# A change to a kernel

A Trainium2 kernel in Tile. Each change is traced through the code before it is run; then its result is given, and at the end why.

## The inputs

From the reference program:

~~~python
D_MODEL = 2048
BATCH = 1
SEQ = 256
DEPTH = 1
RMS_EPS = 1e-6
RWKV_WIDTH = D_MODEL // 2
RWKV_HEAD = 64
RWKV_HEADS = RWKV_WIDTH // RWKV_HEAD
DECAY_RANK = 64
AAA_RANK = 64
GATE_RANK = 160
RWKV_GN_EPS = 64e-5
S5_WIDTH = D_MODEL // 2
S5_GROUP = 16
S5_GROUPS = S5_WIDTH // S5_GROUP
S5_STATE = 64
DT_MIN = 1e-3
DT_MAX = 1e-1
N_GROUPS = 4
EXPERTS_PER_GROUP = 8
N_EXPERTS = N_GROUPS * EXPERTS_PER_GROUP
TOP_K_INNER = 2
D_EXPERT = D_MODEL // 4
RWKV_SPLITS = [RWKV_WIDTH, 2 * RWKV_WIDTH, 3 * RWKV_WIDTH, 3 * RWKV_WIDTH + DECAY_RANK, 3 * RWKV_WIDTH + DECAY_RANK + AAA_RANK]
RWKV_COLS = 3 * RWKV_WIDTH + DECAY_RANK + AAA_RANK + GATE_RANK
IN_SPLITS = [RWKV_COLS, RWKV_COLS + S5_WIDTH, RWKV_COLS + S5_WIDTH + D_MODEL]
IN_COLS = RWKV_COLS + S5_WIDTH + 2 * D_MODEL
kernel_name = "hybrid_rwkv7_s5_hmoe_block"
~~~

The reference program's inputs, by name, type and shape:

~~~text
x: float32 [1, 256, 2048]
norm_mix_g: float32 [1, 2048]
w_in: float32 [1, 2048, 8480]
rwkv_mu: float32 [1, 3360]
rwkv_w0: float32 [1, 1024]
rwkv_w_up: float32 [1, 64, 1024]
rwkv_a0: float32 [1, 1024]
rwkv_a_up: float32 [1, 64, 1024]
rwkv_g_up: float32 [1, 160, 1024]
rwkv_k_k: float32 [1, 1024]
rwkv_k_a: float32 [1, 1024]
rwkv_r_k: float32 [1, 16, 64]
rwkv_ln_w: float32 [1, 1024]
rwkv_ln_b: float32 [1, 1024]
rwkv_w_out: float32 [1, 1024, 2048]
s5_lam_re: float32 [1, 64, 64]
s5_lam_im: float32 [1, 64, 64]
s5_log_step: float32 [1, 64]
s5_b_re: float32 [1, 64, 64, 16]
s5_b_im: float32 [1, 64, 64, 16]
s5_c_re: float32 [1, 64, 16, 64]
s5_c_im: float32 [1, 64, 16, 64]
s5_d: float32 [1, 1024]
s5_w_glu_v: float32 [1, 1024, 2048]
s5_w_glu_g: float32 [1, 1024, 2048]
w_out: float32 [1, 2048, 2048]
norm_ffn_g: float32 [1, 2048]
router_group_w: float32 [1, 2048, 4]
router_group_b: float32 [1, 4]
router_expert_w: float32 [1, 2048, 32]
router_expert_b: float32 [1, 32]
moe_w_gate: float32 [1, 32, 2048, 512]
moe_w_up: float32 [1, 32, 2048, 512]
moe_w_down: float32 [1, 32, 512, 2048]
norm_final_g: float32 [2048]
~~~

## The kernel

This version passes the check below. Parts that the changes do not touch are left out, as marked.

~~~python
import math
from contextlib import ExitStack
import concourse.bass as bass
import concourse.tile as tile
from concourse import mybir
from concourse.masks import make_identity
from concourse._compat import with_exitstack
F32 = mybir.dt.float32
F32R = mybir.dt.float32r
I32 = mybir.dt.int32
AF = mybir.ActivationFunctionType
OP = mybir.AluOpType
AX = mybir.AxisListType
# ... lines 14 to 16 left out
D = 2048
W = 1024
NE = 32
# ... lines 20 to 28 left out
for _n, _w in (("mixg", 16), ("ffng", 16), ("mu", 27), ("w0", 8), ("a0", 8), ("kk", 8), ("ka", 8),
# ... lines 30 to 33 left out
class Timeline:
# ... lines 35 to 38 left out
    def _cells(self, ap):
# ... lines 40 to 42 left out
        ext = sum(st * (k - 1) for st, k in ap.ap[1:])
# ... lines 44 to 52 left out
    def run(self, eng, cost, outs, ins, after=0.0, own=0.0):
# ... lines 54 to 76 left out
class Paced:
    def __init__(self, eng, kind, tl):
        self._e, self._k, self._tl = eng, kind, tl
        self.after = 0.0
    def __getattr__(self, name):
        f = getattr(self._e, name)
        def g(*a, **k):
            aps = [x for x in a if hasattr(x, "tensor")]
            outs = [k[n] for n in ("out", "accum_out") if k.get(n) is not None]
            if not (a and "out" in k):
                outs.append(aps.pop(0)) if "out" not in k else None
            ins = aps + [x for n, x in k.items() if n not in ("out", "accum_out") and hasattr(x, "tensor")]
# ... lines 89 to 104 left out
            else:
                fast = name in ("tensor_scalar", "tensor_copy", "memset")
                c = 0.07 + n * (0.52e-3 if fast else 6.3e-3 if name == "reciprocal" else 1.04e-3)
# ... lines 108 to 112 left out
        return g
_BLOCKS = (["u%d" % j for j in range(8)] + ["lora", "xg"] + [c + str(j) for c in "rkv" for j in range(8)] +
           ["ga%d" % j for j in range(16)] + ["gb%d" % j for j in range(16)])
@with_exitstack
def hybrid_block(ctx: ExitStack, tc: tile.TileContext, x, win, win32, par, lora, gup, sb, sc, wglu, wro, wout,
                 rw, rb, mg, mu_, md, fing, out):
    nc = tc.nc
    ctx.enter_context(tc.manual_schedule())
    cp = ctx.enter_context(tc.tile_pool(name="cp", bufs=1))
    ar = ctx.enter_context(tc.tile_pool(name="ar", bufs=1))
    psA = ctx.enter_context(ExitStack())
    pm = psA.enter_context(tc.tile_pool(name="pm", bufs=1, space=PSUM))
    sf = psA.enter_context(tc.tile_pool(name="sf", bufs=1))
    sw = psA.enter_context(tc.tile_pool(name="sw", bufs=1))
# ... lines 127 to 133 stand in the diff
            DBG(nc, name, ap, shape)
    def slot(name, dtype=F32):
        cnt[0] += 1
        live[0] += 1
        assert live[0] <= NA, name
        dbg("alloc", f"{name}_{cnt[0]}", None)
        return ar.tile([128, 2048], dtype, tag="a", bufs=NA, name=f"{name}_{cnt[0]}")
    def half(name, dtype=F32):
        cnt[0] += 1
        return ar.tile([128, 1024], dtype, tag="b", bufs=NB + 1, name=f"{name}_{cnt[0]}")
    def free(n=1):
        live[0] -= n
    def room(n):
        return live[0] + n <= NA
    def stile(shape, tag, bufs=2, dtype=F32):
        cnt[0] += 1
        return pools[0].tile(shape, dtype, tag=tag, bufs=bufs, name=f"{tag}_{cnt[0]}")
# ... lines 151 to 153 left out
                                                       (nc.gpsimd, "pool")))
    halves = []
    rkv = lambda hf: ["%s%d" % (c, 4 * hf + j) for c in "rkv" for j in range(4)]
    blocks = lambda c, n: ["%s%d" % (c, j) for j in range(n)]
    r0, r1, gb_ = rkv(0), rkv(1), blocks("gb", 16)
    ORDER = (["u0", "u1", "lora"] + r0[:4] + ["u2"] + r0[4:8] + ["u3"] + r0[8:] + ["u4", "xg", "w32", "u5"] +
             gb_[:5] + ["u6"] + gb_[5:10] + ["u7"] + gb_[10:] + r1 + blocks("ga", 16) + blocks("glu", 16) + blocks("ro", 8))
    for n in ORDER:
        if n == "w32":
            halves.append((win32, 512))
            continue
        w = wglu[int(n[3:])] if n[:3] == "glu" else wro[int(n[2:])] if n[:2] == "ro" else win[_BLOCKS.index(n)]
        halves += [(w[:, 0:1024], 1024), (w[:, 1024:2048], 1024)]
    for n in range(4):
# ... lines 168 to 196 stand in the diff
        def __init__(self):
            self.pos = self.nd = self.nh = 0
            self.raw, self.hi, self.lo = {}, {}, {}
            self.there, self.free, self.end = [], [], {}
        def load(self, upto):
            while self.nd < min(upto, len(halves)):
                src, w = halves[self.nd]
                t = half("wr")
                d = t[:, :w] if len(src.shape) == 2 else t.rearrange("p (k c) -> p k c", k=2)
                nc.sync.dma_start(d, src)
                self.raw[self.nd] = t
                clk["dma"] = max(clk["dma"], self.free[self.nd - NB] if self.nd >= NB else 8.0) + 1.5
                self.there.append(clk["dma"] + 2.0)
                self.nd += 1
        def make(self, n, tag):
            w = halves[n][1]
            t = sw.tile([128, 1024], F32R, tag=tag, bufs=NW + 1, name=f"{tag}{n}")
# ... lines 214 to 216 left out
        def next(self):
            i = self.pos
            self.end[i - 1] = clk["pe"]
            while self.nh < min(i + NW + 1, len(halves)):
                n = self.nh
                self.load(n + NB)
                raw = self.raw.pop(n)
                act.after = dve.after = max(self.end.get(n - NW - 1, 0.0), self.there[n])
                t, w = self.make(n, "wh")
                act.copy(t[:, :w], raw[:, :w])
                self.hi[n] = t
                t, w = self.make(n, "wl")
                dve.tensor_tensor(t[:, :w], raw[:, :w], self.hi[n].bitcast(F32)[:, :w], op=OP.subtract)
                act.after = dve.after = 0.0
                self.lo[n] = t
                self.free.append(clk["dve"])
                self.nh += 1
            self.pos += 1
            return self.hi.pop(i), self.lo.pop(i)
    def split(hi, lo, src):
        act.copy(hi, src)
        dve.tensor_tensor(lo, src, hi.bitcast(F32), op=OP.subtract)
    hv = Halves()
    def mm3(ps, w, a, start, stop):
        for i, (x_, y_) in enumerate(((0, 0), (0, 1), (1, 0))):
            pe.matmul(ps, lhsT=w[x_], rhs=a[y_], start=start and i == 0, stop=stop and i == 2)
    xt = [slot("x") for _ in range(2)]
    for i in range(2):
        nc.sync.dma_start(xt[i], x[i * 128:(i + 1) * 128, :])
    hv.load(NB - 1)
    prm = cp.tile([128, NPC], F32, name="prm")
# ... lines 248 to 250 left out
    ident = cp.tile([128, 128], F32, name="ident")
    make_identity(nc, ident)
    jp = half("jp")[:, :128]
    pool.iota(jp, pattern=[[1, 128]], base=0, channel_multiplier=-1, allow_small_or_imprecise_dtypes=True)
    iot = cp.tile([128, T], F32, name="iot")
    pool.iota(iot, pattern=[[1, T]], base=0, channel_multiplier=0, allow_small_or_imprecise_dtypes=True)
    mask = cp.tile([128, 2, 128], F32, name="mask")
    dve.tensor_scalar(mask[:, 0], jp, 0.0, None, op0=OP.is_gt)
    dve.tensor_scalar(mask[:, 1], jp, 0.0, None, op0=OP.is_ge)
    bones = cp.tile([128, 128], F32, name="bones")
# ... lines 261 to 263 left out
    bmean = cp.tile([128, 128], F32, name="bmean")
    dve.tensor_scalar(bmean, bones, 1.0 / 64, None, op0=OP.mult)
    hsel = cp.tile([128, 4, 8], F32, name="hsel")
# ... lines 267 to 270 left out
    hsel_t = cp.tile([8, 4, 128], F32, name="hsel_t")
    cst = cp.tile([128, 8], F32, name="cst")
    for i, v in enumerate((RMS_EPS, GN_EPS, MAGIC, math.pi / 2, 1.0)):
        dve.memset(cst[:, i:i + 1], v)
    c_rms, c_gn, c_magic, c_hpi = (cst[:, i:i + 1] for i in range(4))
    dvd = cp.tile([128, 64], F32, name="dvd")
    om_mu = dvd[:, 0:27]
    dve.tensor_scalar(om_mu, P("mu", 0, 27), -1.0, 1.0, op0=OP.mult, op1=OP.add)
    om_ka = dvd[:, 32:40]
    dve.tensor_scalar(om_ka, P("ka", 0, 8), -1.0, 1.0, op0=OP.mult, op1=OP.add)
    def pmm():
        cnt[0] += 1
        return pm.tile([128, 512], F32, tag="mm", bufs=2, name=f"mm_{cnt[0]}")
    def ps5():
        cnt[0] += 1
        return pm.tile([128, 512], F32, tag="s5", bufs=3, name=f"s5_{cnt[0]}")
    def psd():
        cnt[0] += 1
        return pm.tile([128, 512], F32, tag="sd", bufs=3, name=f"sd_{cnt[0]}")
    hT = [[slot("hT", F32R) for _ in range(2)] for _ in range(2)]
    def hk(k):
        return [t[k // 8][:, (k % 8) * 256:(k % 8 + 1) * 256] for t in hT]
    ps = psd()
    for b in range(4):
        pe.transpose(ps[:8, b * 128:(b + 1) * 128], hsel[:, b], ident)
    dve.tensor_copy(hsel_t.rearrange("p a b -> p (a b)"), ps[:8])
    def rstd(ss, eps_ap, scale):
        r = stile([128, 1], "rs", 4)
        act.activation(r, ss, AF.Sqrt, bias=eps_ap, scale=scale)
        dve.reciprocal(r, r)
        return r
    xs, rr = [], []
    for i in range(2):
        sq = slot("sq")
        ss = stile([128, 1], "ss", 4)
        act.activation(sq, xt[i], AF.Square, accum_out=ss)
        xs.append(sq)
        rr.append(ss)
    for i in range(2):
        r = rstd(rr[i], c_rms, 1.0 / D)
        for g in range(4):
            cs = slice(g * 512, (g + 1) * 512)
            dve.tensor_scalar(xs[i][:, cs], xt[i][:, cs], r, None, op0=OP.mult)
    hr = slot("hr")
    for g in range(4):
        for i in range(2):
            ps = psd()
            for j in range(4):
                pe.transpose(ps[:, j * 128:(j + 1) * 128], xs[i][:, (4 * g + j) * 128:(4 * g + j + 1) * 128], ident)
# ... lines 320 to 325 left out
            split(hi, lo, w_)
    del xt, xs, hr
    free(5)
    done = set()
    def proj(ncol=128):
        ps = pmm()
        if ncol == 32:
            w = hv.next()
# ... lines 334 to 339 left out
        yield from block([hk(k) for k in range(16)], ps)
# ... lines 341 to 346 left out
    def block(acts, ps):
        n = len(acts)
        for k in range(n):
            if k % 8 == 0:
                w = hv.next()
# ... lines 352 to 356 left out
    def s5():
        Cc = slot("Cc")
        nc.gpsimd.dma_start(Cc, sc)
        c = {n: stile([128, 32], "c5" + n, 1) for n in
             ("step", "re", "th", "rho", "fh", "fl", "f", "t0", "t1", "t2", "cs", "sn", "kr", "ki")}
# ... lines 362 to 368 left out
        dve.tensor_scalar(n_, c["th"], 1.0 / TWO_PI, MAGIC, op0=OP.mult, op1=OP.add)
        dve.tensor_scalar(n_, n_, MAGIC, None, op0=OP.subtract)
        P1, P2, P3 = 6.28125, 0.0019350051879882812, 3.0199159819567e-07
        r_ = c["t1"]
        dve.scalar_tensor_tensor(r_, n_, -P1, c["th"], op0=OP.mult, op1=OP.add)
        dve.scalar_tensor_tensor(r_, n_, -P2, r_, op0=OP.mult, op1=OP.add)
        dve.scalar_tensor_tensor(r_, n_, -P3, r_, op0=OP.mult, op1=OP.add)
# ... lines 376 to 379 left out
        act.activation(c["cs"], c["t2"], AF.Sin, bias=c_hpi, scale=-1.0)
        dve.tensor_mul(c["cs"], c["cs"], c["rho"])
        dve.tensor_scalar(c["cs"], c["cs"], 1.0, None, op0=OP.subtract)
# ... lines 383 to 386 left out
        dve.reciprocal(c["t0"], c["t0"])
        yield 0
        dve.tensor_mul(c["kr"], c["cs"], lre)
# ... lines 390 to 393 left out
        dve.tensor_mul(c["t2"], c["cs"], lim)
        dve.tensor_sub(c["ki"], c["ki"], c["t2"])
        dve.tensor_mul(c["ki"], c["ki"], c["t0"])
        dve.tensor_scalar(c["f"], r_, 1.0 / TWO_PI, None, op0=OP.mult)
        dve.tensor_scalar(c["fh"], c["f"], MAGIC / 65536, None, op0=OP.add)
        dve.tensor_scalar(c["fh"], c["fh"], MAGIC / 65536, None, op0=OP.subtract)
# ... lines 400 to 402 left out
        CR, tmp = slot("CR"), slot("ctmp")
# ... lines 404 to 418 left out
        dve.scalar_tensor_tensor(CINv, CINv, -1.0, tv, op0=OP.mult, op1=OP.subtract)
        free(2)
        yield 0
        ring, vring = slot("ring"), slot("vring")
# ... lines 423 to 427 left out
        def tables(q):
            E = ring[:, q % 3 * 512:q % 3 * 512 + 512].rearrange("p (a t) -> p a t", a=2)
            act.activation(E[:, 0], iot, AF.Copy, scale=c["fh"][:, q:q + 1])
            act.activation(E[:, 1], iot, AF.Identity, scale=c["f"][:, q:q + 1], bias=c_magic)
            yield E
            dve.scalar_tensor_tensor(E[:, 0], E[:, 1], MAGIC, E[:, 0], op0=OP.subtract, op1=OP.subtract)
            dve.scalar_tensor_tensor(E[:, 0], iot, c["fl"][:, q:q + 1], E[:, 0], op0=OP.mult, op1=OP.subtract)
            yield
            act.activation(E[:, 1], E[:, 0], AF.Identity, bias=c_magic)
# ... lines 437 to 478 left out
        prods, yps = {}, {}
# ... lines 480 to 524 left out
    def rwkv(hf):
# ... lines 526 to 563 left out
            dve.scalar_tensor_tensor(blk(k1, b), blk(k_, b), col("kk", b), pw[:, T:], op0=OP.mult, op1=OP.mult)
# ... lines 565 to 580 left out
        act.activation(PP, IP, AF.Exp, scale=-C0)
        yield 0
        act.activation(IP, IP, AF.Exp, scale=C0)
        sfac = stile([128, 4], "sfac")
        act.activation(sfac, fac, AF.Exp, scale=-C0)
        act.activation(mid, mid, AF.Exp, scale=C0)
        yield 0
        for b in B4:
            act.activation(blk(k2, b), blk(a_, b), AF.Identity, scale=col("ka", b),
                           bias=om_ka[:, 4 * hf + b:4 * hf + b + 1])
# ... lines 591 to 613 left out
        for i, (src, c) in enumerate(((v_, 0), (v_, 1), (BK[:, :1024], 0), (BK[:, 1024:], 0))):
# ... lines 615 to 636 left out
        def scores(dst, c, which, mk):
            pss = [psd(), psd()]
            for x, (b, ki, a) in enumerate(which):
                for hp in range(2):
                    pr = slice(64 * hp, 64 * hp + 64)
# ... lines 642 to 651 left out
        def upto(dst, c):
# ... lines 653 to 662 left out
        for bb in range(4):
            pr = slice(32 * bb, 32 * bb + 32)
# ... lines 665 to 692 left out
        for c in range(2):
# ... lines 694 to 697 left out
            R = slot("R")
            yield from upto(R, c)
            if c:
                free()
# ... lines 702 to 704 left out
            for h in range(8):
                pe.matmul(Gp[:, 64 * h:64 * h + 64], lhsT=KA[:, (h % 2 * 4 + h // 2) * 128:(h % 2 * 4 + h // 2 + 1) * 128], rhs=VT[c][:, 64 * h:64 * h + 64],
                          start=(h == 0), stop=False, skip_group_check=True)
            if c:
                for b in B4:
                    pe.matmul(Gp[:, 128 * b:128 * b + 128], lhsT=ar4[:, 2 * b + c, 0], rhs=Sb[:, b],
                              start=False, stop=False, skip_group_check=True)
            pool.memset(U, 0.0)
            Up = psd()
            for bb in range(4):
                pr = slice(32 * bb, 32 * bb + 32)
                act.copy(Gs[pr], Gp[pr])
                yield Gs[pr]
                for h in range(8):
                    pe.matmul(Up[pr, 64 * h:64 * h + 64], lhsT=TL[pr, m_of(h)], rhs=Gs[pr, 64 * h:64 * h + 64],
                              start=(h == 0), stop=True, skip_group_check=True)
                act.copy(U[pr], Up[pr])
                yield U[pr]
                if bb < 3:
                    pn = slice(32 * bb + 32, 32 * bb + 64)
                    for h in range(8):
                        pe.matmul(Gp[pn, 64 * h:64 * h + 64], lhsT=mat(AB, h)[:, pn],
                                  rhs=U[:, 64 * h:64 * h + 64], start=False, stop=True, skip_group_check=True)
            if c == 0:
                Sp = psd()
                for h in range(8):
                    o = Sp[64 * (h % 2):64 * (h % 2) + 64, 64 * (h // 2):64 * (h // 2) + 64]
                    hs = slice(64 * h, 64 * h + 64)
                    pe.matmul(o, lhsT=BT[:, hs], rhs=U[:, hs], start=True, stop=False)
                    pe.matmul(o, lhsT=KT[:, hs], rhs=VT[0][:, hs], start=False, stop=True)
                for hp in range(2):
                    pr = slice(64 * hp, 64 * hp + 64)
                    dve.tensor_mul(Sb[pr, :, pr], Sp[pr, 0:256].rearrange("p (b i) -> p b i", b=4),
                                   sfac[pr, :, None].to_broadcast([64, 4, 64]))
            yp = psd()
            for b in B4:
                yo = yp[:, 128 * b:128 * b + 128]
                for hp in range(2):
                    h = 2 * b + hp
                    hs = slice(64 * h, 64 * h + 64)
                    o = yo[64 * hp:64 * hp + 64]
                    pe.matmul(o, lhsT=U[:, hs], rhs=rv(h, 0), start=True, stop=False, skip_group_check=True)
                    pe.matmul(o, lhsT=VT[c][:, hs], rhs=rv(h, 1), start=False, stop=not c,
                              skip_group_check=True)
                if c:
                    pe.matmul(yo, lhsT=Sb[:, b], rhs=ar4[:, 2 * b + c, 1], start=False, stop=True,
                              skip_group_check=True)
            act.copy(YY.rearrange("p (b c t) -> p b c t", b=4, c=2)[:, :, c],
                     yp.rearrange("p (b t) -> p b t", b=4))
            free()
        yield YY
        free(4)
        dbg("y%d" % hf, YY, [128, 1024])
        if hf == 0:
            St["yf"] = slot("Yf")
        q1 = slot("gn")[:, :1024]
        gut = slot("gu")
# ... lines 762 to 764 left out
        for i in range(2):
            hs = slice(512 * i, 512 * i + 512)
# ... lines 767 to 769 left out
            act.activation(q1[:, hs], YY[:, hs], AF.Square)
# ... lines 771 to 775 left out
        nrm = stile([8, T], "nrm", 1)
        act.activation(nrm, pn[:8, :T], AF.Sqrt, bias=c_gn[:8], scale=1.0 / 64)
        dve.reciprocal(nrm, nrm)
        yield nrm, gu1
        for b in B4:
# ... lines 781 to 786 left out
            act.activation(blk(YY, b), blk(YY, b), AF.Identity, scale=col("lnw", b), bias=col("lnb", b))
# ... lines 788 to 792 left out
        free(3)
        done.add(("y", hf))
# ... lines 795 to 797 left out
    def shift(dst, ps, mcol, M=128):
        mu = P("mu", mcol)[:M]
        act.activation(dst, ps[:M, :T], AF.Copy, scale=om_mu[:M, mcol:mcol + 1])
        dve.scalar_tensor_tensor(dst[:, 1:], ps[:M, :T - 1], mu, dst[:, 1:], op0=OP.mult, op1=OP.add)
# ... lines 802 to 804 left out
    def front():
        St["u"] = slot("u")
# ... lines 807 to 809 left out
        LORA = {"lora": ("lw", 24, AF.Tanh, 128, 64), "xg": ("xg1", 25, AF.Sigmoid, 128, 128),
                "w32": ("xg2", 26, AF.Sigmoid, 32, 32)}
        def put(n, ps):
# ... lines 813 to 816 left out
            elif n[0] == "u":
                j = int(n[1:])
                act.copy(St["u"][:, j * T:(j + 1) * T], ps[:, :T])
            elif n[0] == "g":
                i, j = "ab".index(n[1]), int(n[2:])
                act.copy(sgj(i, j), ps[:, :T])
# ... lines 823 to 825 left out
                if j % 8 == 7 and i == 1:
                    nc.sync.dma_start(sgd[j // 8], sg[i][j // 8])
                    free()
            else:
                ti, (hf, b) = "rkv".index(n[0]), divmod(int(n[1:]), 4)
                t, o = ((St["rk", hf], 0), (St["rk", hf], 1024), (St["vb", hf], 0))[ti]
                shift(t[:, o + b * T:o + (b + 1) * T], ps, 8 * ti + 4 * hf + b)
            done.add(n)
# ... lines 834 to 837 left out
        def glu():
            flush()
            while "z" not in done or not room(2):
                yield "drain"
            z = (slot("zh", F32R), slot("zl", F32R))
            for i in range(2):
                hs = slice(i * 1024, (i + 1) * 1024)
                split(z[0][:, hs], z[1][:, hs], St["u"][:, hs])
            free()
            for h in range(2):
                sg[1][h] = slot("sg")
                nc.sync.dma_start(sg[1][h], sgd[h])
            zk = [[t[:, k * T:(k + 1) * T] for t in z] for k in range(8)]
            def put(j, pv, pg):
                tg = stile([128, T], "tg")
# ... lines 853 to 855 left out
            for j in range(16):
# ... lines 857 to 860 left out
                late.append(lambda a=(j, pv, pg): put(*a))
                yield
            free(2)
        for n in ORDER:
# ... lines 865 to 867 left out
            if need:
                flush()
                while not room(len(need)):
                    yield "drain"
            for p_ in need:
                if p_ == "sg":
                    sg["ab".index(n[1])][int(n[2:]) // 8] = slot("sg")
                else:
                    St[p_] = slot(p_[0])
            ps = yield from proj(32 if n == "w32" else 128)
            late.append(lambda n=n, ps=ps: put(n, ps))
            yield
        flush()
        free(4)
        yield from glu()
        flush()
        while ("y", 1) not in done:
            yield "drain"
        Y = (slot("Yh", F32R), slot("Yl", F32R))
        for i in range(2):
            hs = slice(i * 1024, (i + 1) * 1024)
            split(Y[0][:, hs], Y[1][:, hs], St["yf"][:, hs])
        free()
        mh = [[slot("mix", F32R) for _ in range(2)] for _ in range(2)]
        St["mix"] = lambda k: [t[k // 8][:, (k % 8) * T:(k % 8 + 1) * T] for t in mh]
        yk = [[t[:, k * T:(k + 1) * T] for t in Y] for k in range(8)]
        def put_mix(j, ps):
            tg = stile([128, T], "tg")
            dve.tensor_mul(tg, sgj(0, j), ps[:, :T])
            dve.tensor_add(tg, tg, sgj(1, j))
            late.append(lambda: split(*St["mix"](j), tg))
        for j in range(16):
            if j % 2:
                xw.issue(min(xw.n + 1, PRE))
            ps = pmm() if j % 2 else ps5()
            for _ in block(yk, ps):
                pass
            late.append(lambda j=j, ps=ps: put_mix(j, ps))
        flush()
        flush()
        free(6)
    class Side:
        def __init__(self, gen):
            self.gen, self.ready, self.alive, self.eng = gen, 0.0, True, "pe"
        def advance(self):
            try:
                d = next(self.gen)
# ... lines 915 to 927 left out
    s5_side = Side(s5())
    sides = [Side(heads()), s5_side]
    stuck = 0
    for tok in front():
        now = clk["pe"]
        sides.sort(key=lambda s_: (s_ is s5_side) != (St.get("q", 0) < 32 * (now - Z0) / (Z1 - Z0)))
        if tok == "drain":
            stuck = 0 if any(s_.can(now) and s_.advance() for s_ in sides) else stuck + 1
            clk["pe"] += 0.2 * (stuck > 0)
            assert stuck < 200, (live[0], sorted(map(str, done)))
            continue
        while any(s_.can(clk["pe"]) and clk["pe"] < now + SIDE and clk["dve"] <= clk["pe"] + LEAD and
                  clk["act"] <= clk["pe"] + LEAD and s_.advance() for s_ in sides):
# ... lines 941 to 949 stand in the diff
    nc.gpsimd.dma_start(rwt, rw)
    rbt = cp.tile([128, 36], F32, name="rbt")
    nc.gpsimd.dma_start(rbt, rb.to_broadcast([128, 36]))
    dve.tensor_mul(rwt, rwt, P("ffng", 0, 16)[:, :, None].to_broadcast([128, 16, 36]))
    ssp = cp.tile([128, 2, 4], F32, name="ssp")
    pl = psd()
    def after(n, pss):
# ... lines 957 to 970 stand in the diff
        yield
        for i in range(2):
            for j in range(4):
                pe.matmul(pl[:, i * 36:(i + 1) * 36], lhsT=xT[i][:, j * 128:(j + 1) * 128], rhs=rwt[:, 4 * n + j],
                          start=(n == 0 and i == 0 and j == 0), stop=(n == 3 and j == 3), skip_group_check=True)
# ... lines 976 to 982 stand in the diff
        for kh in range(8):
            w = hv.next()
            next(prev, None)
            if kh % 3 == 2:
                xw.issue(xw.n + 1)
            for i in range(2):
                for kk in range(2):
                    k = 2 * kh + kk
                    a = [t[:, i * 128:(i + 1) * 128] for t in mix(k)]
                    wk = [t[:, kk * 512:(kk + 1) * 512] for t in w]
                    for x_, y_ in ((0, 0), (0, 1), (1, 0)):
                        pe.matmul(pss[i], lhsT=a[x_], rhs=wk[y_], start=(k == 0 and x_ + y_ == 0),
                                  stop=(k == 15 and x_ == 1))
# ... lines 996 to 1003 stand in the diff
    act.activation(rr, rr, AF.Sqrt, bias=c_rms, scale=1.0 / D)
    dve.reciprocal(rr, rr)
    lg = cp.tile([128, 2, 36], F32, name="lg")
    for i in range(2):
        dve.scalar_tensor_tensor(lg[:, i], pl[:, i * 36:(i + 1) * 36], rr[:, i], rbt, op0=OP.mult, op1=OP.add)
    next(prev, None)
    free()
    psA.close()
    St.clear()
    del mix
    psB = ctx.enter_context(ExitStack())
    pq = psB.enter_context(tc.tile_pool(name="pq", bufs=1, space=PSUM))
    pools[0] = psB.enter_context(tc.tile_pool(name="sB", bufs=1))
# ... lines 1017 to 1022 stand in the diff
    pool.memset(onesm, 1.0)
    R = lambda n, w: stile([128, 2] + list(w), "ro_" + n, 1)
    bc = lambda ap, *w: ap.to_broadcast([128, 2] + list(w))
    def first_max(src, w, nm):
        m = R(nm + "m", [1])
        dve.tensor_reduce(m, src, axis=AX.X, op=OP.max)
        eq = R(nm + "e", [w])
        dve.tensor_tensor(eq, src, bc(m, w), op=OP.is_lt)
        dve.scalar_tensor_tensor(eq, eq, 100.0, bc(iot[:, None, 0:w], w), op0=OP.mult, op1=OP.add)
        ix = R(nm + "i", [1])
        dve.tensor_reduce(ix, eq, axis=AX.X, op=OP.min)
        oh = R(nm + "o", [w])
        dve.tensor_tensor(oh, bc(iot[:, None, 0:w], w), bc(ix, w), op=OP.is_equal)
# ... lines 1036 to 1046 left out
    dve.tensor_reduce(sel, selp.rearrange("p i g e -> p i e g"), axis=AX.X, op=OP.add)
    m1, oh1 = first_max(sel, 8, "a")
    sel2 = R("sel2", [8])
    dve.scalar_tensor_tensor(sel2, oh1, -1e30, sel, op0=OP.mult, op1=OP.add)
# ... lines 1051 to 1058 left out
    pp = pst("tr", 2)
    pe.matmul(pp[:, 0:32], lhsT=mask[:, 0], rhs=asg[:, 0], start=True, stop=True)
    pe.matmul(pp[:, 32:64], lhsT=onesm, rhs=asg[:, 0], start=True, stop=False)
    pe.matmul(pp[:, 32:64], lhsT=mask[:, 0], rhs=asg[:, 1], start=False, stop=True)
    pos = R("pos", [32])
    dve.scalar_tensor_tensor(pos, pp[:, 0:64].rearrange("p (i e) -> p i e", i=2), 1.0, asg, op0=OP.add, op1=OP.mult)
    dve.tensor_scalar(pos, pos, 1.0, None, op0=OP.subtract)
    dbg("pos", pos, [128, 64])
    gts = R("gts", [32])
    gtr = R("gtr", [32, 2])
    ovd = dr.tile([NE, 128, 2], F32, name="ovd")
    def weights():
        gs = R("gs", [1])
        dve.tensor_reduce(gs, ge, axis=AX.X, op=OP.add)
        gp = R("gp", [1])
        dve.reciprocal(gp, gs)
        w1 = R("w1", [1])
        dve.tensor_scalar(w1, e2, 1.0, None, op0=OP.add)
        dve.reciprocal(w1, w1)
# ... lines 1078 to 1084 left out
        dbg("gts", gts, [128, 64])
# ... lines 1086 to 1088 left out
        dve.scalar_tensor_tensor(ovf, pos, float(CAP), gts, op0=OP.is_ge, op1=OP.mult)
        ov1 = R("ov1", [32])
        dve.tensor_scalar(ov1, pos, float(CAP), None, op0=OP.is_ge)
        ov2 = stile([128, 1], "ov2", 1)
        dve.tensor_reduce(ov2, ov1, axis=AX.XY, op=OP.max)
        pool.dma_start(ovd.rearrange("e p i -> p i e"), ovf)
        return ov2
    G4 = {}
    def gather(b):
        while not room(2):
            yield
        xw.spare = 0
        xg = [slot("xg") for _ in range(2)]
        oh = [stile([128, 4, CAP], "oh%d" % i, 2, F32R) for i in range(2)]
        ogT = half("ogT", F32R).rearrange("p (e t) -> p e t", e=4)
        gs = stile([128, 4, 2], "gs")
        for i in range(2):
            pb = pos[:, i, 4 * b:4 * b + 4][:, :, None].to_broadcast([128, 4, CAP])
            dve.tensor_tensor(oh[i], iot[:, None, 0:CAP].to_broadcast([128, 4, CAP]), pb, op=OP.is_equal)
        G4[b] = (xg, ogT, gs)
        yield
        for d2 in range(8):
            ps = pst("tr", 2)
            for dd in range(2):
                d = 2 * d2 + dd
                for i in range(2):
                    for x_ in range(2):
                        pe.matmul(ps[:, dd * 256:(dd + 1) * 256], lhsT=xn[i][x_][:, d * 128:(d + 1) * 128],
                                  rhs=oh[i].rearrange("p a b -> p (a b)"), start=(i + x_ == 0), stop=(i + x_ == 2))
            for dd in range(2):
                d = 2 * d2 + dd
                act.activation(xg[d // 8][:, (d % 8) * 256:(d % 8 + 1) * 256], ps[:, dd * 256:(dd + 1) * 256],
                               AF.Copy, scale=P("ffng", d))
            yield
        ps = pst("tr", 2)
        for e in range(4):
            for hh in range(2):
                for i in range(2):
                    pe.matmul(ps[64 * hh:64 * hh + 64, 2 * e:2 * e + 2], lhsT=oh[i].bitcast(F32)[:, e],
                              rhs=gtr[:, i, 4 * b + e], start=(i == 0 and e == 0), stop=(i == 1),
                              skip_group_check=True)
        dve.tensor_copy(gs.rearrange("p e x -> p (e x)"), ps[:, 0:8])
        yield
        for e in range(4):
            ps = pst("tr", 2)
            for i in range(2):
                pe.transpose(ps[:CAP, i * 128:(i + 1) * 128], oh[i].bitcast(F32)[:, e], ident)
# ... lines 1136 to 1173 stand in the diff
        if e == 10:
            pov = pst("tr", 2)
            pe.matmul(pov[:, 0:1], lhsT=onesm, rhs=ov2, start=True, stop=True)
            ovn = stile([128, 1], "ovn", 1)
            dve.tensor_scalar(ovn, pov[:, 0:1], 0.0, float(NE), op0=OP.is_gt, op1=OP.mult)
            ovi = stile([128, 1], "ovi", 1, I32)
            dve.tensor_copy(ovi, ovn)
            nov = nc.values_load(ovi[0:1, 0:1], min_val=0, max_val=NE)
        if e == NE - 3:
# ... lines 1183 to 1256 stand in the diff
        for i in range(2):
            dve.tensor_scalar(dg[:, i], ident, rr[:, i], None, op0=OP.mult)
        for d in range(16):
            ps = pst("tr", 2)
            for i in range(2):
                for x_ in range(2):
                    pe.matmul(ps[:, i * 128:(i + 1) * 128], lhsT=xn[i][x_].bitcast(F32)[:, d * 128:(d + 1) * 128],
                              rhs=dg[:, i], start=(x_ == 0), stop=(x_ == 1))
            act.activation(h2[d // 8][:, (d % 8) * 256:(d % 8 + 1) * 256], ps[:, :256], AF.Copy, scale=P("ffng", d))
        free(4)
    with tc.For_i(0, nov, 1) as ev:
# ... lines 1268 to 1278 stand in the diff
                    pe.matmul(pgu[:, ti * 256:(ti + 1) * 256], lhsT=wt[:, k * 128:(k + 1) * 128],
                              rhs=h2[k // 8][:, (k % 8) * 256:(k % 8 + 1) * 256], start=(k == 0), stop=(k == 15))
            hf_ = hid[:, f * 256:(f + 1) * 256]
            act.activation(hf_, pgu[:, 0:256], AF.Silu)
            dve.tensor_mul(hf_, hf_, pgu[:, 256:512])
        wd = [slot("owd") for _ in range(4)]
        for f in range(4):
# ... lines 1286 to 1303 stand in the diff
    win = f["w_in"][0].reshape(16, 128, 8480)
    r0, k0, v0, lo, xg, u0, ga, gb = 0, 1024, 2048, 3072, 3200, 3360, 4384, 6432
    starts = [u0 + 128 * j for j in range(8)] + [lo, xg]
    for base, n in ((r0, 8), (k0, 8), (v0, 8), (ga, 16), (gb, 16)):
        starts += [base + 128 * j for j in range(n)]
    W1 = np.empty((66, 128, 16, 128), np.float32)
    for i, s in enumerate(starts):
        W1[i] = win[:, :, s:s + 128].transpose(1, 0, 2)
    w32 = win[:, :, 3328:3360].transpose(1, 0, 2).reshape(128, 512)
    col = lambda a: a.reshape(-1, 128).T
    mu = f["rwkv_mu"][0]
    mucols = np.zeros((128, 27), np.float32)
    mucols[:, :26] = mu[:3328].reshape(26, 128).T
    mucols[:32, 26] = mu[3328:]
    stc = lambda a: a.reshape(32, 128).T
    lst = np.repeat(f["s5_log_step"][0][:, None], 64, axis=1)
    par = np.concatenate([col(f["norm_mix_g"][0]), col(f["norm_ffn_g"][0]), mucols,
# ... lines 1321 to 1323 left out
                          stc(f["s5_lam_im"][0]), stc(lst)], axis=1)
    lora = np.concatenate([f["rwkv_w_up"][0], f["rwkv_a_up"][0]], axis=0)
    sb = np.zeros((4, 2, 16, 8, 2, 2, 64), np.float32)
    scm = np.zeros((2, 64, 2, 32, 2, 16), np.float32)
    for a, (bn, cn) in enumerate((("s5_b_re", "s5_c_re"), ("s5_b_im", "s5_c_im"))):
# ... lines 1329 to 1336 left out
    rwm = np.concatenate([f["router_group_w"][0], f["router_expert_w"][0]], axis=1)
    rbm = np.concatenate([f["router_group_b"][0], f["router_expert_b"][0]])[None]
    return dict(x=f["x"][0], win=W1.reshape(66, 128, 2048), win32=w32, par=par, lora=lora, gup=f["rwkv_g_up"][0],
                sb=sb.reshape(128, 2048), sc=scm.reshape(128, 2048), wglu=wglu, wro=wro, wout=f["w_out"][0],
                rw=rwm.reshape(16, 128, 36).transpose(1, 0, 2), rb=rbm, mg=f["moe_w_gate"][0], mu_=f["moe_w_up"][0],
                md=f["moe_w_down"][0], fing=f["norm_final_g"][None])
_OUTS = [((T, D), "float32")]
def kernel(**inputs):
# ... lines 1345 to 1360 left out
    return r.results[0]["out_0_dram"].reshape(1, T, D)
~~~

## The check

Each version is built for the chip and then run in the instruction-level simulator with its race detector on. The run must end, and the outputs must be finite and agree with the reference within bounds. A version can fail by a data race, a semaphore race, a deadlock, NaN or inf, wrong values, a read of memory that it has not written, or a refusal by the build. The simulator fills memory that was never written with NaN and refuses most reads of bytes that still belong to an earlier tile. Tile gives a tile its slot at its first write; tiles of one tag take their slots in the order in which the code first writes them, while other ready work may be reordered; a deadlock over slots is found when the kernel is built.

## Change 1, to the kernel above

~~~diff
--- before.py
+++ after.py
@@ -127,7 +127,7 @@
     pools = [sf]
     dr = ctx.enter_context(tc.tile_pool(name="dr", bufs=1, space=DRAM))
     cnt = [0]
-    NA, NB, NW = 18, 4, 2
+    NA, NB, NW, NX = 18, 4, 2, 2
     live = [0]
     def dbg(name, ap, shape):
         if DBG is not None:
@@ -168,29 +168,39 @@
         for kh in range(8):
             halves.append((wout[kh * 256:(kh + 1) * 256, n * 512:(n + 1) * 512].rearrange("(k p) c -> p k c", p=128), 1024))
     etiles = []
-    for e in range(NE):
-        for kg in range(4):
-            for src in (mg, mu_):
-                etiles.append((4, src[e, kg * 512:(kg + 1) * 512, :].rearrange("(k p) c -> p k c", p=128)))
-        for kg in range(4):
-            etiles.append((1, md[e, kg * 128:(kg + 1) * 128, :]))
+    for e in range(NE + 1):
+        if e < NE:
+            for kg in range(4):
+                for src in (mg, mu_):
+                    etiles.append(src[e, kg * 512:(kg + 1) * 512, :])
+        if e:
+            etiles += [md[e - 1, :, t * 512:(t + 1) * 512] for t in range(4)]
     class Experts:
         def __init__(self):
-            self.n = self.pos = self.spare = 0
-            self.t = {}
+            self.n = self.pos = self.spare = self.more = 0
+            self.t, self.used = {}, []
         def issue(self, upto=10 ** 6, spare=0):
-            while self.n < min(upto, len(etiles)) and room(1 + spare):
-                t = slot("wt")
-                k, src = etiles[self.n]
-                nc.sync.dma_start(t.rearrange("p (k c) -> p k c", k=k) if k > 1 else t, src)
-                self.t[self.n] = t
+            while self.n < min(upto, len(etiles)) and (self.more or room(1 + spare)):
+                x_ = self.more > 0
+                if x_:
+                    self.more -= 1
+                    t = pools[0].tile([128, 2048], F32, tag="wx", bufs=NX, name=f"wx{self.n}")
+                else:
+                    t = slot("wt")
+                nc.sync.dma_start(t.rearrange("p (k c) -> p k c", k=4),
+                                  etiles[self.n].rearrange("(k p) c -> p k c", p=128))
+                self.t[self.n] = (t, x_)
                 self.n += 1
         def next(self):
             self.issue(self.pos + 1)
             self.pos += 1
-            return self.t.pop(self.pos - 1)
-        def done(self, n):
-            free(n)
+            t, x_ = self.t.pop(self.pos - 1)
+            self.used.append(x_)
+            return t
+        def done(self):
+            self.more += sum(self.used)
+            free(len(self.used) - sum(self.used))
+            self.used = []
             self.issue(spare=self.spare)
     xw = Experts()
     class Halves:
@@ -941,9 +951,11 @@
             pass
     dbg("front", clk, None)
     mix = St["mix"]
-    acc = [slot("acc") for _ in range(2)]
-    for i in range(2):
-        nc.gpsimd.dma_start(acc[i], x[i * 128:(i + 1) * 128, :])
+    acc = [slot("acc").rearrange("p (i c) -> p i c", i=2) for _ in range(2)]
+    for h in range(2):
+        nc.gpsimd.dma_start(acc[h], x.rearrange("(i p) c -> p i c", i=2)[:, :, h * 1024:(h + 1) * 1024])
+    def A(i, c, w=512):
+        return acc[c // 1024][:, i, c % 1024:c % 1024 + w]
     xn = [[slot("xn", F32R) for _ in range(2)] for _ in range(2)]
     rt = slot("rt")
     rwt = rt[:, :576].rearrange("p (k e) -> p k e", k=16)
@@ -957,14 +969,14 @@
         xT = [rt[:, 576 + 512 * i:1088 + 512 * i] for i in range(2)]
         pts = [None, None]
         for i in range(2):
-            a = acc[i][:, n * 512:(n + 1) * 512]
+            a = A(i, n * 512)
             dve.tensor_add(a, a, pss[i])
             act.activation(xT[i], a, AF.Square, accum_out=ssp[:, i, n:n + 1])
         yield
         for i in range(2):
             pts[i] = psd()
             for j in range(4):
-                pe.transpose(pts[i][:, j * 128:(j + 1) * 128], acc[i][:, n * 512 + j * 128:n * 512 + (j + 1) * 128], ident)
+                pe.transpose(pts[i][:, j * 128:(j + 1) * 128], A(i, n * 512 + j * 128, 128), ident)
         yield
         for i in range(2):
             act.copy(xT[i], pts[i])
@@ -976,7 +988,7 @@
         yield
         for i in range(2):
             cs = slice(n * 512, (n + 1) * 512)
-            split(xn[i][0][:, cs], xn[i][1][:, cs], acc[i][:, cs])
+            split(xn[i][0][:, cs], xn[i][1][:, cs], A(i, n * 512))
     prev = iter(())
     for n in range(4):
         pss = [pmm(), pmm()] if n % 2 else [ps5(), ps5()]
@@ -996,8 +1008,6 @@
         prev = after(n, pss)
     for _ in range(4):
         next(prev)
-    for i in range(2):
-        dbg("x2_%d" % i, acc[i], [128, 2048])
     free(4)
     rr = cp.tile([128, 2, 1], F32, name="rr")
     dve.tensor_reduce(rr, ssp, axis=AX.X, op=OP.add)
@@ -1017,6 +1027,7 @@
     def pst(tag, bufs, shape=(128, 512)):
         cnt[0] += 1
         return pq.tile(list(shape), F32, tag=tag, bufs=bufs, name=f"{tag}_{cnt[0]}")
+    xw.more = NX
     xw.issue(spare=2)
     dbg("lg", lg, [128, 72])
     onesm = stile([128, 128], "onesm", 1, F32)
@@ -1136,38 +1147,68 @@
             for hh in range(2):
                 act.copy(ogT[64 * hh:64 * hh + 64, e], ps[:CAP, :T])
             yield
-    def scatter(e, ys):
+    ssf = cp.tile([128, 2, 4], F32, name="ssf")
+    fin = {}
+    def finish(t):
+        for i in range(2):
+            a = A(i, t * 512)
+            act.activation(fin["sq"][:, i * 512:(i + 1) * 512], a, AF.Square, accum_out=ssf[:, i, t:t + 1])
+            dve.tensor_mul(fin["o"][i][:, t * 512:(t + 1) * 512], a, fin["g"][:, t * 512:(t + 1) * 512])
+    def store():
+        r = stile([128, 2, 1], "rl")
+        dve.tensor_reduce(r, ssf, axis=AX.X, op=OP.add)
+        act.activation(r, r, AF.Sqrt, bias=c_rms, scale=1.0 / D)
+        dve.reciprocal(r, r)
+        for h in range(2):
+            for i in range(2):
+                o = fin["o"][i][:, h * 1024:(h + 1) * 1024]
+                if i:
+                    act.activation(o, o, AF.Copy, scale=r[:, i])
+                else:
+                    dve.tensor_scalar(o, o, r[:, i], None, op0=OP.mult)
+                nc.sync.dma_start(out[i * 128:(i + 1) * 128, h * 1024:(h + 1) * 1024], o)
+    def scatter(e, t, ys):
         ogT = G4[e // 4][1]
+        ps = [pst("sc", 3) for _ in range(2)]
         for i in range(2):
-            for hh in range(2):
-                pr = slice(64 * hh, 64 * hh + 64)
-                for n in range(2):
-                    ps = pst("sc", 2)
-                    for x_ in range(2):
-                        pe.matmul(ps, lhsT=ogT[pr, e % 4, i * 128:(i + 1) * 128],
-                                  rhs=ys[x_][pr, n * 512:(n + 1) * 512], start=(x_ == 0), stop=(x_ == 1))
-                    a = acc[i][:, hh * 1024 + n * 512:hh * 1024 + (n + 1) * 512]
-                    dve.tensor_add(a, a, ps)
-                    yield
-    ssf = cp.tile([128, 2, 4], F32, name="ssf")
-    def last_norm():
-        for i in range(2):
-            r = stile([128, 1], "ss", 4)
-            dve.tensor_reduce(r, ssf[:, i], axis=AX.X, op=OP.add)
-            act.activation(r, r, AF.Sqrt, bias=c_rms, scale=1.0 / D)
-            dve.reciprocal(r, r)
-            o = slot("o")
-            for c0, c1 in ((0, 1024), (1024, 2048)) if i == 0 else ((0, 1024), (1024, 1536), (1536, 2048)):
-                dve.scalar_tensor_tensor(o[:, c0:c1], acc[i][:, c0:c1], r, fg[:, c0:c1], op0=OP.mult, op1=OP.mult)
-                nc.sync.dma_start(out[i * 128:(i + 1) * 128, c0:c1], o[:, c0:c1])
-        free(2)
-    def square(i, c):
-        act.activation(o512[:, (4 * i + c) % 2], acc[i][:, c * 512:(c + 1) * 512], AF.Square, accum_out=ssf[:, i, c:c + 1])
+            for x_ in range(2):
+                for hh in range(2):
+                    pr = slice(64 * hh, 64 * hh + 64)
+                    pe.matmul(ps[hh][:, i * 256:(i + 1) * 256], lhsT=ogT[pr, e % 4, i * 128:(i + 1) * 128],
+                              rhs=ys[pr, x_ * 256:(x_ + 1) * 256], start=(x_ == 0), stop=(x_ == 1))
+        for hh in range(2):
+            c = t % 2 * 512 + hh * 256
+            a = acc[t // 2][:, :, c:c + 256]
+            dve.tensor_add(a, a, ps[hh].rearrange("p (i c) -> p i c", i=2))
+        if e == NE - 1:
+            finish(t)
+    def down(e, hT_):
+        g = G4[e // 4][2][:, e % 4, 0:1]
+        for t in range(4):
+            wd = xw.next()
+            yp = pst("y", 2)
+            for k in range(4):
+                lt = hT_[:, (k % 2) * 128 + (k // 2) * 64:(k % 2) * 128 + (k // 2) * 64 + 64]
+                for hh in range(2):
+                    pe.matmul(yp[64 * hh:64 * hh + 64, 0:256], lhsT=lt,
+                              rhs=wd[:, k * 512 + hh * 256:k * 512 + (hh + 1) * 256],
+                              start=(k == 0), stop=(k == 3), skip_group_check=True)
+            xw.done()
+            ys = half("ys", F32R)
+            act.activation(ys[:, 0:256], yp[:, 0:256], AF.Copy, scale=g)
+            dve.scalar_tensor_tensor(ys[:, 256:512], yp[:, 0:256], g, ys.bitcast(F32)[:, 0:256], op0=OP.mult,
+                                     op1=OP.subtract)
+            back()
+            todo.append((e, t, ys))
+    todo = []
+    def back():
+        while todo:
+            scatter(*todo.pop())
     gq = gather(0)
-    sq_ = iter(())
     next(gq)
     ov2 = weights()
-    for e in range(NE):
+    hd_, hT_ = None, None
+    for e in range(NE + 1):
         if e % 4 == 1 and e // 4 + 1 < NE // 4:
             xw.spare = 2
             gq = gather(e // 4 + 1)
@@ -1183,74 +1224,56 @@
             xw.spare = 1
         if e == NE - 2:
             xw.spare = 0
-            fg, f1 = slot("fg"), half("f1")
-            f2 = half("f2")
-            nc.gpsimd.dma_start(f1[0:1], fing[:, 0:1024])
-            nc.gpsimd.dma_start(f2[0:1], fing[:, 1024:2048])
+            fin["g"], f1 = slot("fg"), half("f1")
+            for h in range(2):
+                nc.gpsimd.dma_start(f1[32 * h:32 * h + 1], fing[:, h * 1024:(h + 1) * 1024])
         if e == NE - 1:
             for n in range(4):
-                ps = pst("tr", 2)
-                pe.matmul(ps, lhsT=onesm[0:1], rhs=(f1, f2)[n // 2][0:1, n % 2 * 512:(n % 2 + 1) * 512], start=True, stop=True)
-                act.copy(fg[:, n * 512:(n + 1) * 512], ps)
-        xw.issue(spare=xw.spare)
-        xg, _, gs = G4[e // 4]
-        lh = lambda k: xg[k // 8][:, (k % 8) * 256 + (e % 4) * 64:(k % 8) * 256 + (e % 4) * 64 + 64]
-        gu = pst("gu", 2)
-        for kg in range(4):
-            if e == 0:
-                next(gq)
-                next(gq)
-            wg_, wu_ = xw.next(), xw.next()
-            for kk in range(4):
-                k = 4 * kg + kk
-                for ti, wt in enumerate((wg_, wu_)):
-                    for hh in range(2):
-                        pe.matmul(gu[64 * hh:64 * hh + 64, ti * 256:(ti + 1) * 256], lhsT=lh(k),
-                                  rhs=wt[:, kk * 512 + hh * 256:kk * 512 + (hh + 1) * 256],
-                                  start=(k == 0 and ti == 0), stop=(k == 15), skip_group_check=True)
-                if kk % 2:
-                    next(sq_, None)
-                    if e:
+                ps, h = pst("tr", 2), 32 * (n // 2)
+                pe.matmul(ps, lhsT=onesm[h:h + 1], rhs=f1[h:h + 1, n % 2 * 512:(n % 2 + 1) * 512], start=True, stop=True)
+                act.copy(fin["g"][:, n * 512:(n + 1) * 512], ps)
+        if e < NE:
+            xg, _, gs = G4[e // 4]
+            lh = lambda k: xg[k // 8][:, (k % 8) * 256 + (e % 4) * 64:(k % 8) * 256 + (e % 4) * 64 + 64]
+            gu = pst("gu", 1)
+            for kg in range(4):
+                if e == 0:
+                    next(gq)
+                    next(gq)
+                wg_, wu_ = xw.next(), xw.next()
+                for kk in range(4):
+                    k = 4 * kg + kk
+                    for ti, wt in enumerate((wg_, wu_)):
+                        for hh in range(2):
+                            pe.matmul(gu[64 * hh:64 * hh + 64, ti * 256:(ti + 1) * 256], lhsT=lh(k),
+                                      rhs=wt[:, kk * 512 + hh * 256:kk * 512 + (hh + 1) * 256],
+                                      start=(k == 0 and ti == 0), stop=(k == 15), skip_group_check=True)
+                    if kk % 2 and e:
                         next(gq, None)
-            xw.done(2)
-        for _ in sq_:
-            pass
-        if e % 4 in (0, 3):
-            for _ in gq:
-                pass
-        if e % 4 == 3:
-            free(2)
-        hd = stile([128, 256], "hd")
-        r = gs[:, e % 4, 1:2]
-        act.activation(hd, gu[:, 0:256], AF.Silu, scale=r)
-        dve.scalar_tensor_tensor(hd, gu[:, 256:512], r, hd, op0=OP.mult, op1=OP.mult)
-        hps = pst("tr", 2)
-        for j in range(2):
-            pe.transpose(hps[:, j * 128:(j + 1) * 128], hd[:, j * 128:(j + 1) * 128], ident)
-        hT_ = stile([128, 256], "hT_")
-        act.copy(hT_, hps[:, 0:256])
-        yps = [pst("y", 2) for _ in range(2)]
-        for kg in range(4):
-            wd = xw.next()
-            lt = hT_[:, (kg % 2) * 128 + (kg // 2) * 64:(kg % 2) * 128 + (kg // 2) * 64 + 64]
-            for n in range(2):
-                for hh in range(2):
-                    pe.matmul(yps[n][64 * hh:64 * hh + 64], lhsT=lt,
-                              rhs=wd[:, hh * 1024 + n * 512:hh * 1024 + (n + 1) * 512],
-                              start=(kg == 0), stop=(kg == 3), skip_group_check=True)
-            xw.done(1)
-        ys = [half("ys", F32R) for _ in range(2)]
-        g = gs[:, e % 4, 0:1]
-        for n in range(2):
-            cs = slice(n * 512, (n + 1) * 512)
-            act.activation(ys[0][:, cs], yps[n], AF.Copy, scale=g)
-            dve.scalar_tensor_tensor(ys[1][:, cs], yps[n], g, ys[0].bitcast(F32)[:, cs], op0=OP.mult, op1=OP.subtract)
-        sq_ = scatter(e, ys)
-    act.activation(ovn, c_rms, AF.Sqrt)
-    o512 = half("o512").rearrange("p (a b) -> p a b", a=2)
-    for n, _ in enumerate(sq_):
-        square(n // 4, n % 4)
-    last_norm()
+                xw.done()
+                back()
+            if e % 4 in (0, 3):
+                for _ in gq:
+                    pass
+            if e % 4 == 3:
+                free(2)
+            hd = stile([128, 256], "hd")
+            r = gs[:, e % 4, 1:2]
+            act.activation(hd, gu[:, 0:256], AF.Silu, scale=r)
+            dve.scalar_tensor_tensor(hd, gu[:, 256:512], r, hd, op0=OP.mult, op1=OP.mult)
+        else:
+            act.activation(ovn, c_rms, AF.Sqrt)
+            fin["sq"], fin["o"] = half("sq"), [slot("o") for _ in range(2)]
+        if e:
+            down(e - 1, hT_)
+        if e < NE:
+            hps = pst("tr", 2)
+            for j in range(2):
+                pe.transpose(hps[:, j * 128:(j + 1) * 128], hd[:, j * 128:(j + 1) * 128], ident)
+            hT_ = stile([128, 256], "hT_")
+            act.copy(hT_, hps[:, 0:256])
+    back()
+    store()
     with tc.If(nov > 0):
         h2 = [slot("h2") for _ in range(2)]
         dg = stile([128, 2, 128], "dg", 1)
@@ -1268,11 +1291,11 @@
         gt = stile([128, 2], "ogt", 1)
         nc.sync.dma_start(gt, ovd[bass.ds(ev, 1)].rearrange("e p i -> p (e i)"))
         hid = slot("ohid")
+        wts = [slot("owt") for _ in range(4)]
         for f in range(4):
-            pgu = pst("gu", 2)
+            pgu = pst("gu", 1)
             for ti, src in enumerate((mg, mu_)):
-                wt = slot("owt")
-                free()
+                wt = wts[(2 * f + ti) % 4]
                 nc.sync.dma_start(wt.rearrange("p (k c) -> p k c", k=16),
                                   src[bass.ds(ev, 1)].rearrange("e (k p) c -> p (e k) c", p=128)[:, :, f * 128:(f + 1) * 128])
                 for k in range(16):
@@ -1286,18 +1309,17 @@
             nc.sync.dma_start(wd[f], md[bass.ds(ev, 1)].rearrange("e (f p) c -> p (e f) c", p=128)[:, f, :])
         for i in range(2):
             for n in range(4):
-                ps = pst("sc", 2)
+                ps = pst("sc", 3)
                 for f in range(4):
                     pe.matmul(ps, lhsT=hid[:, f * 256 + i * 128:f * 256 + i * 128 + 128],
                               rhs=wd[f][:, n * 512:(n + 1) * 512], start=(f == 0), stop=(f == 3))
-                a = acc[i][:, n * 512:(n + 1) * 512]
+                a = A(i, n * 512)
                 dve.scalar_tensor_tensor(a, ps, gt[:, i:i + 1], a, op0=OP.mult, op1=OP.add)
-        free(5)
+        free(9)
     with tc.If(nov > 0):
-        for i in range(2):
-            for c in range(4):
-                square(i, c)
-        last_norm()
+        for t in range(4):
+            finish(t)
+        store()
 def _lay_out(inputs):
     import numpy as np
     f = {k: np.asarray(v) for k, v in inputs.items()}
~~~

### Trace

1. Hunks in order.
 - `NX = 2` is added.
 - `etiles` is rebuilt: gate/up of e, then four `md[e-1]` column tiles. `Experts` gains `more` and `used`, plus tag "wx" with 2 bufs of 8 KiB from `pools[0]`.
 - `acc` becomes two [128,2,1024] views, read through `A(i,c,w)` in `after`; the x2 dbg lines go.
 - `xw.more = NX` is set once pool sB is open.
 - `last_norm` and `square` become `finish` and `store`; `scatter` works per 512 columns; `down` and `back` are new.
 - PSUM tags: "sc" 2→3, "gu" 2→1.
 - The expert loop runs to NE+1, with down one expert late. `f1` holds both gain halves at partitions 0 and 32.
 - The overflow loop holds four `owt` slots and frees 9.

2. PSUM space. tr 2 + sc 3 + gu 1 + y 2 = 8 banks, exactly the eight available. The loop's `pst("gu", 1)` and `pst("sc", 3)` match the new counts.

3. Tile order against consumption. Is each tile taken the one expected? e=0 lists 8 gate/up and consumes 8; `down` is skipped by `if e:`. For e=1: 8 of expert 1, then 4 of `md[0]`, and the code runs the gate, then `down(0, hT_)`. For e=32: only 4 of `md[31]`, and the code runs only `down(31)`. Total 256+128=384 on both sides. Every source is [512,512], so `"(k p) c -> p k c", p=128` gives k=4, c=512, the shape of the destination.

4. Slots of tag "a". After the router: acc 2 + xn 4 = 6, besides the weight tiles already issued. `xw.issue(spare=2)` first takes two wx, then slots while live+3≤18, stopping at 16; `gather(0)` takes 2, making 18. `done()` frees only non-wx tiles, moves wx back to `more`, and clears `used`. In the gate there are two `next` calls per `done`, and in `down` one, each after the matmuls that read the tile.
 Could `gather` spin in `while not room(2)`? `spare = 2` makes each later issue stop at live 16, and wx issues do not count, so dones lower live to 16 well before the drain at e%4==3.
 With both xg sets live, 8 slots + 2 wx remain, enough for a `next`.

5. The end of the slots. At e=29 spare is 1, so live ≤17; at e=30 `fin["g"]` makes at most 18. After the gate of e=31 only 8 tiles remain and all are issued, given 9 slots plus 2 wx. `free(2)` and `down(30)` leave 6+1+at most 4 = 11; the two "o" slots make 13. After `down(31)`: 9. Overflow: h2 makes 11, `free(4)` makes 7, then ohid 1 + owt 4 + owd 4 = 16. `free(9)` matches. The assert holds.

6. Tag "b", five halves. `ys` for t is written before `back()` pops t-1: two live. Is an ogT overwritten too early? The pending scatter of expert 4b+3, t=3 runs in iteration 4b+5 after kg=0. `gather(b+2)` is first advanced there, but writes its ogT only after its eight d2 steps and the gs step, thus later. Even counting three ogT plus one ys gives 4. f1 and sq come when only one group's ogT remains. `gs` has two bufs: gs(b) is last read by `down(4b+3)` in iteration 4b+4, before `gather(b+2)` exists.

7. `down` by hand. `hps` column j*128+hh*64+tok holds hidden (2hh+j)*128+p, so k=2hh+j gives `(k % 2) * 128 + (k // 2) * 64`, as written, and wd row block k is the same hidden range. Rows 64hh.. of yp hold output columns t*512+hh*256. Two `start` matmuls share a bank but write quadrants 0-1 and 2-3; the Trainium skill's PSUM page clears bits per bank and written quadrant, so neither clears the other's sums. ACT writes `ys[:, 0:256]`, and the DVE line reads it, so their reads of the yp bank are ordered.

8. `scatter`. Bank ps[hh] receives i=0 x0, x1, then i=1 x0, x1. The second start clears bits, not data, and the i=0 sum is already complete. Rows 0-63 and 64-127 are different row tiles; the PSUM page warns against two of these in one bank, but hh picks the bank. With three slots a bank changes from hh=0 to hh=1 later, after its DVE `tensor_add` has read it, which depends on all its matmuls. Destination c = t%2*512+hh*256 in `acc[t // 2]`, both i: column t*512+hh*256, equal to step 7. The DVE add has one PSUM input, which is legal.

9. `A`. For c=1536, w=512: acc[1], offset 512, inside 1024. The x loads put row i*128+p in [p,i]. Transposes use w=128 inside a half.

10. The pipeline. hd of e is formed, then `down(e-1, hT_)` reads the old hT_, then the new one is written; both tags have two bufs. With one gu bank, the next gate waits for the DVE read of `gu[:, 256:512]`, which is emitted before it; nothing circular.

11. Final norm. `fin["sq"]` and `fin["o"]` are set before `down(31)`, so before any `finish`. `finish(3)` comes from the last `back()`, before `store()`, so all eight ssf cells are written. f1 rows 0 and 32 are both loaded, and `onesm[h:h+1]` starts on the same partition. Result acc·g·rstd, as before. In the overflow branch o is rewritten; its first output DMAs must have read it, so the second write to `out` follows the first.

12. SBUF. wx adds 16 KiB to sB, while sw's 2·3·4=24 KiB is gone by then. ar is 18·8+5·4=164 KiB. Visible cp is about 7 KiB and visible sB about 14 KiB plus 16, roughly 201 of some 208. Declarations are partly left out, so no exact total can be formed; the printed ones show no overflow.

13. Names. No use of `last_norm`, `square`, `sq_`, `fg`, `f2`, `o512` or `done(n)` on xw is printed after the change. `g` in `down` is a [128,1] scalar from the right group.

14. Weighing. No fault was found. The riskiest new access is the delayed scatter's read of ogT and ys; it closes on `back()` standing after each gate `xw.done()`, ahead of the next group's ogT write. The remaining doubt is SBUF space. The forecast is a pass.

Verdict before the run: it passes the check (chance of passing: 83 in 100).

### Result

The version passed the check.

## Why change 1 passed

A near version deadlocked:

~~~text
DeadlockException: Deadlock detected!
Tile owt_1805_16339 (needed by I-16323, BassTileLoopBlock from kernel.py::1290) is waiting for a slot of tag 'a' of pool 'ar' (bufs=18); only 7 of that tag's slots are held (by acc_591_8131, acc_592_8132, fg_1702_15693, h2_1783_16222, h2_1784_16223, o_1762_16083, o_1763_16084), but this control-flow block can't start until as many are free as its body uses.
If the tiles on a line above must be live at the same time, raise bufs= for their tag or give some of them another tag.
  line 1380, in kernel: with _tile.TileContext(nc) as tc:
~~~

From that version to this one:

~~~diff
--- before.py
+++ after.py
@@ -1292,9 +1292,9 @@
         nc.sync.dma_start(gt, ovd[bass.ds(ev, 1)].rearrange("e p i -> p (e i)"))
         hid = slot("ohid")
+        wts = [slot("owt") for _ in range(4)]
         for f in range(4):
             pgu = pst("gu", 1)
             for ti, src in enumerate((mg, mu_)):
-                wt = slot("owt")
-                free()
+                wt = wts[(2 * f + ti) % 4]
                 nc.sync.dma_start(wt.rearrange("p (k c) -> p k c", k=16),
                                   src[bass.ds(ev, 1)].rearrange("e (k p) c -> p (e k) c", p=128)[:, :, f * 128:(f + 1) * 128])
@@ -1316,5 +1316,5 @@
                 a = A(i, n * 512)
                 dve.scalar_tensor_tensor(a, ps, gt[:, i:i + 1], a, op0=OP.mult, op1=OP.add)
-        free(5)
+        free(9)
     with tc.If(nov > 0):
         for t in range(4):
~~~

The near version broke on the overflow loop's demand on tag "a". By the near run's message, the loop block cannot start until as many slots are free as its body uses. It lists seven held: two `acc`, one `fg`, two `h2` and two `o`. With `bufs=18`, 11 are free.

The near body called `slot("owt")` 8 times (4 f × 2 sources), besides one "ohid" and four "owd". That makes 13 tiles, likely the counted use, and 13 > 11. Its `free()` only lowers the Python counter `live`, so the assert saw nothing.

Here `wts = [slot("owt") for _ in range(4)]` stands ahead of the f loop and `wt = wts[(2 * f + ti) % 4]` reuses the four. The body uses 1 + 4 + 4 = 9 tiles, 9 ≤ 11, and `free(9)` matches.

The 8-tile body also stood in the passing kernel. There `o = slot("o")` was created inside each `last_norm()` call, so no "o" was needed across the loop: likely five held, 13 free, 13 used, an exact fit. The change keeps `fin["o"]` for the `finish` and `store` calls after the loop, which takes two slots more.

On a chip. No chip run of this version is shown, and a pass in the simulator leaves that open.

The trace in hindsight. Step 5 decided it: 7 held after `free(4)`, then ohid 1 + owt 4 + owd 4 gives 16 of 18, and `free(9)` matches. Those numbers recount correctly, but they were closed on "The assert holds"; that assert tests `live`, not the slots a loop body reserves, and the near version satisfied it too. The rule comes from the message, and the trace did not state it.

Step 14 named the delayed scatter as riskiest, while the near version broke at the loop's reservation. Step 12 rested on left-out declarations; the pass settles that SBUF space suffices for the build. It also settles, in the simulator, the `ogT` and `ys` reuse of step 6 and the single "gu" bank of step 10.

To carry over. When a change keeps tiles that the body does not use alive across a Tile loop block, add the held slots of the tag to every tile the loop body creates under it, and compare with `bufs`; a Python live counter lowered between allocations does not show this.
